# A change to a kernel

A Trainium2 kernel in Tile. Each change is traced through the code before it is run; then its result is given, and at the end why.

## The inputs

From the reference program:

~~~python
D_MODEL = 1024
BATCH = 1
SEQ = 256
DEPTH = 1
PLE_DIM = 256
N_DIFF_HEADS = 8
DIFF_HEAD_DIM = 64
DIFF_V_DIM = 2 * DIFF_HEAD_DIM
N_RET_HEADS = 4
RET_KEY_DIM = 128
RET_VAL_DIM = 2 * RET_KEY_DIM
D_FF = 4 * D_MODEL
Q_BLOCK = 128
RET_CHUNK = 128
EPS = 1e-6
DIFF_QK_W = N_DIFF_HEADS * 2 * DIFF_HEAD_DIM
DIFF_V_W = N_DIFF_HEADS * DIFF_V_DIM
RET_QK_W = N_RET_HEADS * RET_KEY_DIM
RET_V_W = N_RET_HEADS * RET_VAL_DIM
IN_SPLITS = (DIFF_QK_W, DIFF_QK_W, DIFF_V_W,
             RET_QK_W, RET_QK_W, RET_V_W, RET_V_W,
             D_MODEL, D_MODEL)
D_IN = sum(IN_SPLITS)
D_MIX = D_MODEL
MLA_HEADS = 8
MLA_NOPE = 64
MLA_ROPE = 32
MLA_V = 64
MLA_Q_RANK = 384
MLA_KV_RANK = 256
ROPE_BASE = 10000.0
MOBA_HEADS = 8
MOBA_HEAD_DIM = 64
MOBA_BLOCK = 256
MOBA_TOPK = 3
D_FF_2 = 2816
FFN_RES = 0.5
NEG_INF = -1e30
IN_SPLITS_2 = (MLA_Q_RANK, MLA_KV_RANK, MLA_ROPE,
             MOBA_HEADS * MOBA_HEAD_DIM, MOBA_HEADS * MOBA_HEAD_DIM, MOBA_HEADS * MOBA_HEAD_DIM)
def setup_inputs(seed=0):
    out = dict(first_inputs(seed))
    for name, value in second_inputs(seed + 1).items():
        if name != "x":
            out[name + "_2"] = value
    return out
def setup_inputs(seed=0):
    import zlib
    import numpy as np
    out = dict(_drawn_inputs(seed))
    spreads = {}
    factors = {'g_mix': 2.747,
     'lam_k1': 4.012,
     'lam_q2': 4.191,
     'g_diff_sub': 6.138,
     'g_ret_sub': 8.0,
     'g_mlp': 3.106,
     'g_ple': 200.0,
     'ffn1_norm_2': 6.52,
     'mix_norm_2': 6.453,
     'mla_q_norm_2': 8.0,
     'mla_kv_norm_2': 8.0,
     'ffn2_norm_2': 7.572,
     'final_norm_2': 20.45}
    for name, (base, spread) in spreads.items():
        noise = np.random.default_rng([zlib.crc32(name.encode()), seed]).standard_normal(out[name].shape)
        drawn = base * np.exp(spread * noise) if base else spread * noise
        out[name] = __import__('jax').numpy.asarray(drawn.astype(out[name].dtype))
    for name, factor in factors.items():
        out[name] = (out[name] * factor).astype(out[name].dtype)
    return out
~~~

## The kernel

This version passes the check below. Parts that the changes do not touch are left out, as marked.

~~~python
import math
from collections import deque
from contextlib import ExitStack
import numpy as np
import concourse.bacc as bacc
import concourse.bass as bass
import concourse.tile as tile
from concourse import mybir
from concourse.bass_utils import run_bass_kernel_spmd
F32 = mybir.dt.float32
F32R = mybir.dt.float32r
I32 = mybir.dt.int32
AF = mybir.ActivationFunctionType
OP = mybir.AluOpType
AX = mybir.AxisListType
S = 256
D = 1024
EPS = 1e-6
BIG = 1e32
LAM_INIT = 0.8 - 0.6 * math.exp(0.0)
SLOPES = [2.0 ** -(h + 1) for h in range(8)]
MLA_SCALE = 96.0 ** -0.5
RET_SCALE = 128.0 ** -0.5
N_RAW = 3
N_HL = 5
N_R = 12
L_PLE = 2
L_MIX = 3
L_FFN = 3
Y1 = 0
Y2 = 2
Y3 = 2
N_WARM = 6
N_L = 4
N_P = 2
N_F = 10
class Pair:
    def __init__(self, hi, lo):
        self.hi, self.lo = hi, lo
class Banks:
    def __init__(self, ps, name):
        self.tiles = [ps.tile([128, 512], F32, name=f"{name}_{b}") for b in range(2)]
    def __getitem__(self, key):
        return self.tiles[key[1]][(key[0],) + key[2:]]
class Net:
    def __init__(self, nc, tc, ctx, I, out):
        self.nc, self.tc, self.I, self.out = nc, tc, I, out
        self.sb = ctx.enter_context(tc.tile_pool(name="sb", bufs=1))
        self.tmp = ctx.enter_context(tc.tile_pool(name="tmp", bufs=2))
        self.ps = ctx.enter_context(tc.tile_pool(name="ps", bufs=1, space=bass.MemoryType.PSUM))
        ctx.enter_context(tc.manual_schedule())
        self.raw = [self.sb.tile([128, 2048], F32, name=f"raw{i}") for i in range(N_RAW)]
        self.wh = [self.sb.tile([128, 1024], F32R, name=f"wh{i}") for i in range(N_HL)]
        self.wl = [self.sb.tile([128, 1024], F32R, name=f"wl{i}") for i in range(N_HL)]
        self.rfree = deque(self.sb.tile([128, 1024], F32R, name=f"r{i}") for i in range(N_R))
        self.ffree = deque(self.sb.tile([128, 1024], F32, name=f"f{i}") for i in range(N_F))
        self.G = [Banks(self.ps, f"g{i}") for i in range(2)]
        self.B01 = Banks(self.ps, "b01")
        self.B2 = self.ps.tile([128, 512], F32, name="b2")
        self.B3 = self.ps.tile([128, 512], F32, name="b3")
        self.ng = 0
        self.nsmall = 0
        self.pieces = []
        self.units = []
        self.queue = deque()
        self.active = []
        self.wait = 0
        self.held = set()
        self.Lfree = deque(self.sb.tile([128, 2, 384], F32, name=f"L{i}") for i in range(N_L))
        self.pfree = deque(self.sb.tile([128, 2, 384], F32, name=f"pT{i}") for i in range(N_P))
    def R(self):
        self.minr = min(getattr(self, "minr", 99), len(self.rfree) - 1)
        return self.rfree.popleft()
    def Fs(self):
        self.minf = min(getattr(self, "minf", 99), len(self.ffree) - 1)
        return self.ffree.popleft()
    def freeR(self, *ts):
        self.rfree.extend(ts)
    def freeF(self, *ts):
        self.ffree.extend(ts)
    def small(self, n, dt=F32):
        self.nsmall += 1
        return self.sb.tile([128, n], dt, name=f"sm{self.nsmall}")
    def few(self, n, dt=F32):
        return self.tmp.tile([128, 8], dt, name="few", tag="few", bufs=96)[:, :n]
    def pair(self, n):
        hs = [self.R() for _ in range((n + 3) // 4)]
        ls = [self.R() for _ in range((n + 3) // 4)]
        p = Pair([hs[t // 4][:, t % 4 * 256:t % 4 * 256 + 256] for t in range(n)],
                 [ls[t // 4][:, t % 4 * 256:t % 4 * 256 + 256] for t in range(n)])
        p.slots = hs + ls
        p.hs, p.ls = hs, ls
        return p
    def mm(self, out, a, b, start, stop):
        self.nc.tensor.matmul(out, a, b, start=start, stop=stop, skip_group_check=True)
    def mm3(self, out, ah, al, bh, bl, start, stop):
        self.mm(out, ah, bh, start, False)
        self.mm(out, ah, bl, False, False)
        self.mm(out, al, bh, False, stop)
    def tr(self, out, a, n=128):
        self.nc.tensor.transpose(out, a, self.ident[:n, :n])
    def act(self, out, a, f=AF.Copy, **k):
        self.nc.scalar.activation(out, a, f, **k)
    def tt(self, out, a, b, op):
        self.nc.vector.tensor_tensor(out, a, b, op=op)
    def ts(self, out, a, s1, s2, op0, op1=None):
        if op1 is None:
            self.nc.vector.tensor_scalar(out, a, s1, None, op0=op0)
        else:
            self.nc.vector.tensor_scalar(out, a, s1, s2, op0=op0, op1=op1)
    def stt(self, out, a, s, b, op0, op1):
        self.nc.vector.scalar_tensor_tensor(out, a, s, b, op0=op0, op1=op1)
    def sub_hi(self, lo, z, hi):
        self.tt(lo, z, hi.bitcast(F32), OP.subtract)
# ... lines 115 to 138 left out
    def piece(self, parts, units):
        p = len(self.pieces)
        self.pieces.append(parts)
        for i, (off, size, u) in enumerate(units):
            u["piece"], u["off"], u["size"] = p, off, size
            u["last"] = i == len(units) - 1
            self.units.append(u)
    def dma_piece(self, p, part=None):
        if p >= len(self.pieces):
            return
        raw = self.raw[p % N_RAW]
        for src, off, a, pitch, c0, n in self.pieces[p]:
            dst = raw[:, off:off + a * pitch].rearrange("p (a b) -> p a b", b=pitch)[:, :, c0:c0 + n]
            k = slice(0, a) if part is None else slice(part * (a // 2), (part + 1) * (a // 2))
            self.nc.sync.dma_start(dst[:, k, :], src[:, k, :])
    def wsrc(self, j):
        u = self.units[j]
        n = u["size"]
        return (self.raw[u["piece"] % N_RAW][:, u["off"]:u["off"] + n],
                self.wh[j % N_HL][:, :n], self.wl[j % N_HL][:, :n])
    def split_hi(self, upto):
        while self.nhi <= min(upto, len(self.units) - 1):
            src, hi, _ = self.wsrc(self.nhi)
            self.act(hi, src)
            self.nhi += 1
    def split_lo(self, upto):
        while self.nlo <= min(upto, len(self.units) - 1):
            src, hi, lo = self.wsrc(self.nlo)
            self.sub_hi(lo, src, hi)
            u = self.units[self.nlo]
            if u["last"]:
                self.dma_piece(u["piece"] + N_RAW)
            self.nlo += 1
    @staticmethod
    def wap(w, r0, nk, c0, n):
        return w[r0:r0 + 128 * nk, c0:c0 + n].rearrange("(k p) n -> p k n", p=128)
    def unit(self, pe, pre=None, post=None):
        return {"pe": pe, "pre": pre, "post": post}
    def run_units(self):
        held = deque()
        for i, u in enumerate(self.units):
            self.at = i
# ... lines 181 to 189 left out
            if u["post"]:
                held.append(u["post"])
            while held and (self.xstat or not getattr(held[0], "scaled", False)):
                held.popleft()()
    def launch(self, gen, gap=1, when=None):
        self.queue.append((gen, gap, when, self.at + 2))
    def step(self):
        for g in list(self.active):
            try:
                next(g)
            except StopIteration:
                self.active.remove(g)
        self.wait -= 1
        while self.queue and self.wait <= 0:
# ... lines 204 to 208 left out
            next(gen)
            self.active.append(gen)
    def now(self, gen):
        self.active.append(gen)
    def want(self, *banks):
        while self.held & set(banks):
            yield
    def get(self, free):
        while not free:
            yield
        return free.popleft()
    def drain(self, cond):
        n = 0
        while not cond():
            self.at += 1
            self.step()
            n += 1
            assert n < 200, "tasks do not end"
        self.drained = getattr(self, "drained", 0) + n
    def ws_pe(self, outs, act, kts, first, last, n=512):
        def pe(hi, lo):
            js, ts = range(len(kts)), range(n // 128)
            for j, t in ([(j, t) for t in ts for j in js] if last else [(j, t) for j in js for t in ts]):
                c = slice(j * n + t * 128, j * n + t * 128 + 128)
                a, kt = act(), kts[j]
                self.mm3(outs()[t], hi[:, c], lo[:, c], a.hi[kt], a.lo[kt],
                         first and j == 0 and t % 2 == 0, last and j == len(kts) - 1)
        return pe
    def as_pe(self, outs, act, kts, n, first, last, blocks=(0, 1)):
        def pe(hi, lo):
            a = act()
            for j, kt in enumerate(kts):
                for b in blocks:
                    t = slice(b * 128, b * 128 + 128)
                    c = slice(j * n, j * n + n)
                    o = outs()[b]
                    self.mm(o, a.hi[kt][:, t], hi[:, c], first and j == 0, False)
                    self.mm(o, a.hi[kt][:, t], lo[:, c], False, False)
                    self.mm(o, a.lo[kt][:, t], hi[:, c], False, last and j == len(kts) - 1)
        return pe
    def gemm(self, w, act, c0, kind, post, kts=range(8), r0=0, pre=None, n=512, scaled=False, per=None, halves=False):
        kts = list(kts)
        st = {}
        def begin():
            if pre:
                pre()
            st["g"] = self.G[self.ng % 2]
            self.ng += 1
        def outs():
            g = st["g"]
            if kind == "ws":
                return [g[:, t // 2, t % 2 * 256:t % 2 * 256 + 256] for t in range(4)]
            return [g[:, b, :n] for b in range(2)]
        def end():
            post(st["g"])
        end.scaled = scaled
        if halves:
            for h in range(2):
                def outs2(h=h):
                    return [st["g"][:, h, t * 256:t * 256 + 256] for t in range(2)]
                def end2(h=h):
                    post(st["g"], h)
                end2.scaled = scaled
                us = []
                for i in range(2):
                    f = self.ws_pe(outs2, act, kts[4 * i:4 * i + 4], i == 0, i == 1, 256)
                    us.append((1024 * i, 1024, self.unit(f, begin if h == i == 0 else None, end2 if i else None)))
                self.piece([(self.wap(w, r0 + 128 * kts[0], 8, c0 + 256 * h, 256), 0, 8, 256, 0, 256)], us)
            return
        per = per or (2 if n > 256 else 4)
        units = []
        for i in range(0, len(kts), per):
            ks = kts[i:i + per]
            first, last = i == 0, i + per >= len(kts)
            f = (self.ws_pe(outs, act, ks, first, last) if kind == "ws"
                 else self.as_pe(outs, act, ks, n, first, last))
            units.append((ks, self.unit(f, begin if first else None, end if last else None)))
        for i in range(0, len(units), 2):
            two = units[i:i + 2]
            ks = [k for u in two for k in u[0]]
            us, off = [], 0
            for kk, u in two:
                us.append((off, len(kk) * n, u))
                off += len(kk) * n
            self.piece([(self.wap(w, r0 + 128 * ks[0], len(ks), c0, n), 0, len(ks), n, 0, n)], us)
    def prologue(self):
        nc, sb, I = self.nc, self.sb, self.I
        x = I["x"]
        xt = [self.Fs(), self.Fs()]
        def load_x(h):
            for b in range(2):
                c = slice(h * 512, h * 512 + 512)
                nc.sync.dma_start(xt[b][:, c], x[0, b * 128:b * 128 + 128, c])
# ... lines 302 to 305 left out
        rows0 = sb.tile([8, 128], F32, name="rows0")
        rows = sb.tile([62, 128], F32, name="rows")
        def load_gain(name, n, dst):
            nc.sync.dma_start(dst, bass.AP(tensor=I[name].tensor, offset=I[name].offset, ap=[[128, n], [1, 128]]))
# ... lines 310 to 325 left out
        self.ones = sb.tile([128, 128], F32, name="ones")
        nc.gpsimd.memset(self.ones, 1.0)
        self.ident = sb.tile([128, 128], F32, name="ident")
# ... lines 329 to 331 left out
        self.g = sb.tile([128, 70], F32, name="gains")
        self.rb = sb.tile([128, 256], F32, name="rb")
        self.rb1 = sb.tile([128, 256], F32, name="rb1")
        self.diag = sb.tile([128, 2, 128], F32, name="diag")
        self.acc = [sb.tile([128, 256], F32, name=f"acc{i}") for i in range(2)]
# ... lines 337 to 340 left out
        gm = self.gc("g_mix")
        banks = [self.B01[:, 0], self.B01[:, 1], self.B2, self.B3] + [self.G[1][:, i % 2, i // 2 * 256:] for i in range(4)]
        def warm(n):
            for _ in range(n):
                self.mm(self.G[0][:, 0, 0:128], self.ones, self.ones, True, True)
        def transposes(ts):
            for t in ts:
                for b in range(2):
                    self.tr(banks[t][:, b * 128:b * 128 + 128], xt[b][:, t * 128:t * 128 + 128])
        warm(4)
        transposes(range(2))
        nc.tensor.transpose(self.B3[:, 504:512], rows0, self.ident[:8, :8])
        self.act(self.g[:, 0:8], self.B3[:, 504:512])
        transposes(range(2, 4))
        transposes(range(4, 8))
# ... lines 356 to 364 left out
        def stats():
            yield
            for i in range(2):
                x1 = self.xT[1].rearrange("p (a b c) -> p a b c", b=2, c=256)[:, :, i, :]
                self.act(x1, self.G[1][:, i].rearrange("p (a c) -> p a c", c=256))
            junk = self.Fs()
            ss, ms = self.few(2), self.few(2)
            self.act(junk, xt[0], AF.Square, accum_out=ss[:, 0:1])
            yield
            self.act(junk, xt[1], AF.Square, accum_out=ss[:, 1:2])
            yield
            self.ts(ms, ss, 1.0 / D, EPS, OP.mult, OP.add)
            self.rsqrt(ms, 2, self.r)
            self.make_diag()
            self.freeF(junk, *xt)
            for t in range(4):
                self.act(self.xtile(t), banks[t][:, 0:256])
# ... lines 382 to 393 left out
    def gc(self, name):
        r0 = self.gcol[name][0]
        return lambda t: self.g[:, r0 + t:r0 + t + 1]
    def rest_of_prologue(self):
        nc, sb, I = self.nc, self.sb, self.I
        s1, s2 = self.Fs(), self.Fs()
        self.dm = sb.tile([128, 384], F32, name="dm")
# ... lines 401 to 409 left out
        self.pt = sb.tile([128, 2, 256], F32, name="p_tok")
# ... lines 411 to 423 left out
        self.tt(lp, lv[:, 0::2, :], lv[:, 1::2, :], OP.mult)
        nc.vector.tensor_reduce(ls, lp, axis=AX.X, op=OP.add)
        le = self.few(2)
        self.act(le, ls, AF.Exp)
# ... lines 428 to 436 left out
        self.decay = sb.tile([128, 4, 384], F32, name="decay")
# ... lines 438 to 441 left out
    def positions(self):
        nc, sb = self.nc, self.sb
        f = self.Fs()
        posr, pk, neg = f.bitcast(I32)[:, 0:256], f[:, 256:512], f[:, 512:896]
        posc, pq = self.few(2, I32), self.small(2)
        P = self.I["positions_2"]
# ... lines 448 to 451 left out
        yield
        nc.vector.tensor_copy(pq, posc)
        nc.vector.tensor_copy(pk, posr)
        self.dm2, self.mask = self.decay[:, 0, :], self.decay[:, 1, :]
        for c, k, b in ((slice(0, 128), slice(0, 128), 0), (slice(128, 384), slice(0, 256), 1)):
# ... lines 457 to 477 left out
        self.CC = sb.tile([128, 2, 32], F32, name="rope_cos")
        self.SS = sb.tile([128, 2, 32], F32, name="rope_sin")
# ... lines 480 to 487 left out
    def causal(self, t, fill):
        for c in (slice(0, 128), slice(256, 384)):
            self.nc.gpsimd.affine_select(t[:, c], t[:, c], pattern=[[-1, 128]], compare_op=OP.is_ge, fill=fill,
                                         base=0, channel_multiplier=1)
    def make_diag(self, r=None):
        r = self.r if r is None else r
        for b in range(2):
            self.ts(self.diag[:, b, :], self.ident, r[:, b:b + 1], None, OP.mult)
    def bcast(self, rb):
        self.mm(self.B3[:, 256:512], self.ones, self.diag.rearrange("p a b -> p (a b)"), True, True)
        self.act(rb, self.B3[:, 256:512])
    def mean_sq(self, a, o):
        for b in range(2):
            self.mm(o[:, b:b + 1], a[:, b * 128:b * 128 + 128], self.mean_col, True, True)
# ... lines 502 to 520 left out
    def add_up(self, a, cs):
        for i, c in enumerate(cs[1:]):
            self.nc.gpsimd.tensor_tensor(a, a if i else cs[0], c, op=OP.add)
    def chain(self, ts, weighted=False, late=2):
# ... lines 525 to 527 left out
        for _ in range(late):
            yield
        yield from self.want("B3")
        o, ms = self.B3[:, 0:4], self.few(4)
        for i in range(2 if weighted else 1):
            self.mean_sq(self.acc[i], o[:, 2 * i:2 * i + 2])
# ... lines 534 to 541 left out
        yield
        yield from self.want("B3")
        self.bcast(self.rb)
        self.xstat = True
        if weighted:
            self.make_diag(self.r1)
            yield
            yield
            yield from self.want("B3")
            self.bcast(self.rb1)
            gf = self.gc("g_final")
# ... lines 553 to 558 left out
    def xtile(self, t):
        return self.xT[t // 4][:, t % 4 * 256:t % 4 * 256 + 256]
# ... lines 561 to 574 left out
    def group_tiles(c, h=None):
        return range(4 * c, 4 * c + 4) if h is None else range(4 * c + 2 * h, 4 * c + 2 * h + 2)
    def drop_x(self):
        if self.xn.slots:
            self.freeR(*self.xn.slots)
            self.xn.slots = []
    def lo_x(self, t, g):
        self.stt(self.nx.lo[t], self.xtile(t), g(t), self.nx.hi[t].bitcast(F32), OP.mult, OP.subtract)
    def rb2(self, rb=None):
        rb = self.rb if rb is None else rb
        return rb[:, None, :].to_broadcast([128, 2, 256])
    @staticmethod
    def v2(ap):
        return ap.rearrange("p (a b) -> p a b", b=256)
    def split2(self, zs, hi, lo):
        for _ in self.split2_later(zs, hi, lo):
            pass
    def split2_later(self, zs, hi, lo):
        cs = [slice(0, 512), slice(512, 1024)]
        for z, c in zip(zs, cs):
            self.act(hi[:, c], z)
        yield
        for z, c in zip(zs, cs):
            self.sub_hi(lo[:, c], z, hi[:, c])
    def ev_rows(self, g, scale=None):
        f = self.Fs()
        for b in range(2):
            z = self.v2(f[:, b * 512:b * 512 + 512])
            if scale is None:
                self.tt(z, self.v2(g[:, b]), self.rb2(), OP.mult)
            else:
                self.stt(z, self.v2(g[:, b]), scale, self.rb2(), OP.mult, OP.mult)
        return f
    def ev_tok(self, g, f=AF.Copy):
        s = self.Fs()
        for b in range(2):
            self.act(s[:, b * 512:b * 512 + 512], g[:, b], f, scale=self.r[:, b:b + 1])
        return s
    def block1_mix(self):
        w = self.I["w_in"][0]
        X = lambda: self.xn
        self.qa, self.ka, self.va = {}, {}, {}
        def qk(dst, key, c0, scale=None):
            def post(g):
                dst[key] = self.ev_rows(g, scale)
            self.gemm(w, X, c0, "ws", post, scaled=True)
        def vv(dst, key, c0, after=None):
            def post(g):
                dst[key] = self.ev_tok(g)
                if after:
                    after()
            self.gemm(w, X, c0, "as", post, scaled=True)
# ... lines 627 to 637 left out
        def heads(i):
            def go():
                self.dY[i] = self.Fs()
                if i == 0:
                    self.ya, self.yr = self.pair(8), self.pair(8)
                for l in range(4):
                    self.launch(self.diff_head(i, l), 3)
                self.launch(self.diff_norm(i), 1, lambda: self.dn[i] == 4)
            return go
# ... lines 647 to 652 left out
        def rets():
            for c in range(2):
                self.rY[c] = self.Fs()
            for h in range(4):
                self.launch(self.ret_head(h), 2)
            self.launch(self.ret_norm(), 1, lambda: self.rn == 4 and len(self.rg) == 2)
        vv(self.ret, "v1", 4608, rets)
        def gr(c):
            def post(g):
                self.rg[c] = self.ev_tok(g, AF.Silu)
            self.gemm(w, X, 5120 + 512 * c, "as", post)
# ... lines 664 to 668 left out
        def gate(key, c0, drop=False):
            def sigmoid(f):
                self.act(f, f, AF.Sigmoid)
                yield
            def post(g):
                self.gate[key] = self.ev_rows(g)
                self.now(sigmoid(self.gate[key]))
                if drop:
                    self.drop_x()
            self.gemm(w, X, c0, "ws", post)
# ... lines 679 to 683 left out
        def post_r(c):
            def post(g):
                f = self.gate["r", c]
                for b in range(2):
                    s = slice(b * 512, b * 512 + 512)
                    self.tt(f[:, s], f[:, s], g[:, b], OP.mult)
            return post
        def post_a(c):
            def post(g):
                f, a = self.gate["r", c], self.gate["a", c]
                hi, lo = self.mix.hs[c], self.mix.ls[c]
                for b in range(2):
                    s = slice(b * 512, b * 512 + 512)
                    self.tt(a[:, s], a[:, s], g[:, b], OP.mult)
                    self.tt(a[:, s], a[:, s], f[:, s], OP.add)
                self.split2([a[:, 0:512], a[:, 512:1024]], hi, lo)
                self.freeF(f, a)
                if c == 1:
                    self.freeR(*self.ya.slots, *self.yr.slots)
            return post
        def need(cond):
            return lambda: self.drain(cond)
        for c in range(2):
            self.gemm(self.I["w_branch_ret"][0], yr, 512 * c, "ws", post_r(c), pre=need(lambda: self.rfin))
        def need_a():
            self.drain(lambda: self.dfin[0] and self.dfin[1])
            if not hasattr(self, "mix"):
                self.mix = self.pair(8)
        for c in range(2):
            self.gemm(self.I["w_branch_diff"][0], ya, 512 * c, "ws", post_a(c), pre=need_a)
        def post_o(c):
            def post(g, h=None):
                def add(t):
                    i = t % 4
                    self.tt(self.xtile(t), self.xtile(t), g[:, i // 2, i % 2 * 256:i % 2 * 256 + 256], OP.add)
                ts = self.group_tiles(c, h)
                self.new_x(ts, add, self.gc("g_mlp"))
                if ts[-1] == 7:
                    self.freeR(*self.mix.slots)
                self.now(self.chain(ts))
            return post
        for c in range(2):
            self.gemm(self.I["w_out"][0], lambda: self.mix, 512 * c, "ws", post_o(c), halves=c == 1)
    def scores(self, q, k):
        for e in range(2):
            self.mm(self.B01[:, e, 0:128], q[e][:, 0:128], k[e][:, 0:128], True, True)
        for e in range(2):
            self.mm(self.B01[:, e, 128:384], q[e][:, 128:256], k[e], True, True)
    def softmax(self, logits, L):
        logits(L)
        nm, s, rs = self.few(4), self.few(4), self.few(4)
        for b, c in ((0, slice(0, 128)), (1, slice(128, 384))):
            self.nc.vector.tensor_reduce(nm[:, 2 * b:2 * b + 2], L[:, :, c], axis=AX.X, op=OP.max, negate=True)
        yield
        for b, c in ((0, slice(0, 128)), (1, slice(128, 384))):
# ... lines 739 to 741 left out
        yield
        self.nc.vector.reciprocal(rs, s)
        return rs
    def probsT(self, ps, src, dst):
        for i in range(3):
            self.tr(ps[:, i * 128:i * 128 + 128], src[:, i * 128:i * 128 + 128])
        self.act(dst, ps[:, 0:384])
    def values(self, o, n, pT, v):
        for qb, ks in ((0, (0,)), (1, (0, 1))):
            for kb in ks:
                t = slice(qb * 128, qb * 128 + 128) if kb == 0 else slice(256, 384)
                self.mm(o[:, qb * n:qb * n + n], pT[:, t], v(kb), kb == 0, kb == qb)
    def diff_head(self, i, l):
        h = 4 * i + l
        c = slice(l * 256, l * 256 + 256)
        rows = (slice(0, 64), slice(64, 128))
        L = yield from self.get(self.Lfree)
        yield from self.want("B01")
        self.scores([self.qa[i][r, c] for r in rows], [self.ka[i][r, c] for r in rows])
        def logits(L):
            for e in range(2):
                self.stt(L[:, e], self.dm, -SLOPES[h], self.B01[:, e, 0:384], OP.mult, OP.add)
        rs = yield from self.softmax(logits, L)
        rl = self.few(2)
        self.ts(rl, rs[:, 1::2], self.lam[:, 0:1], None, OP.mult)
        for b, cc in ((0, slice(0, 128)), (1, slice(128, 384))):
            self.ts(L[:, 1, cc], L[:, 1, cc], rl[:, b:b + 1], None, OP.mult)
            self.stt(L[:, 0, cc], L[:, 0, cc], rs[:, 2 * b:2 * b + 1], L[:, 1, cc], OP.mult, OP.subtract)
        yield
        yield
        pT = yield from self.get(self.pfree)
        yield from self.want("B2")
        self.probsT(self.B2, L[:, 0], pT[:, 0])
        self.Lfree.append(L)
        yield
        yield from self.want("B3")
        o = self.B3[:, 0:256]
        self.values(o, 128, pT[:, 0], lambda kb: self.va[i][:, kb * 512 + l * 128:kb * 512 + l * 128 + 128])
        self.pfree.append(pT)
        Y = self.dY[i][:, c]
        self.act(Y, o)
        junk = self.tmp.tile([128, 256], F32, name="jk", tag="jk", bufs=2)
        for b in range(2):
            bs = slice(b * 128, b * 128 + 128)
            self.act(junk[:, bs], Y[:, bs], AF.Square, accum_out=self.dss[i][:, 2 * l + b:2 * l + b + 1])
        self.dn[i] += 1
    def split_rows(self, o, g, hi, lo):
        for a, gc, h in zip(o, g, hi):
            self.act(h, a, scale=gc)
        yield
        for a, gc, h, l in zip(o, g, hi, lo):
            self.stt(l, a, gc, h.bitcast(F32), OP.mult, OP.subtract)
    def diff_norm(self, i):
        self.freeF(self.qa[i], self.ka[i], self.va[i])
        ms = self.few(8)
        self.ts(ms, self.dss[i], 1.0 / 128, EPS, OP.mult, OP.add)
        r = self.rsqrt(ms, 8, self.dss[i])
        yield
        Y = self.dY[i]
        for l in range(4):
            for b in range(2):
                s = Y[:, l * 256 + b * 128:l * 256 + b * 128 + 128]
                self.ts(s, s, r[:, 2 * l + b:2 * l + b + 1], None, OP.mult)
        yield
        yield
        for p in range(2):
            yield from self.want("B2")
            self.held.add("B2")
            for l in (2 * p, 2 * p + 1):
                for b in range(2):
                    self.tr(self.B2[:, l % 2 * 256 + b * 128:l % 2 * 256 + b * 128 + 128],
                            Y[:, l * 256 + b * 128:l * 256 + b * 128 + 128])
            t = 4 * i + 2 * p
            yield from self.split_rows([self.B2[:, 0:256], self.B2[:, 256:512]], [self.gd[:, 0:1]] * 2,
                                       self.ya.hi[t:t + 2], self.ya.lo[t:t + 2])
            self.held.remove("B2")
            yield
        self.freeF(Y)
        self.dfin[i] = True
    def ret_head(self, h):
        c = slice(h * 256, h * 256 + 256)
        q, k = self.ret["q"][:, c], self.ret["k"][:, c]
        p = self.B2
        pT = yield from self.get(self.pfree)
        yield from self.want("B2")
        self.mm(p[:, 0:256], k[:, 0:128], q, True, True)
        self.mm(p[:, 256:384], k[:, 128:256], q[:, 128:256], True, True)
        self.stt(pT[:, 0], p[:, 0:384], RET_SCALE, self.decay[:, h, :], OP.mult, OP.mult)
        yield
        yield
        yield from self.want("B3")
        o = self.B3
        v = self.ret[f"v{h // 2}"]
        self.values(o, 256, pT[:, 0], lambda kb: v[:, kb * 512 + h % 2 * 256:kb * 512 + h % 2 * 256 + 256])
        self.pfree.append(pT)
        Y = self.rY[h // 2][:, h % 2 * 512:h % 2 * 512 + 512]
        self.act(Y, o)
        junk = self.tmp.tile([128, 256], F32, name="jk", tag="jk", bufs=2)
        for b in range(2):
            self.act(junk, Y[:, b * 256:b * 256 + 256], AF.Square, accum_out=self.rss[:, 2 * h + b:2 * h + b + 1])
        self.rn += 1
    def ret_norm(self):
        self.freeF(*self.ret.values())
        ms = self.few(8)
        self.ts(ms, self.rss, 1.0 / 256, EPS, OP.mult, OP.add)
        r = self.rsqrt(ms, 8, self.rss)
        yield
        def scale(h):
            for b in range(2):
                s = self.rY[h // 2][:, h % 2 * 512 + b * 256:h % 2 * 512 + b * 256 + 256]
                g = self.rg[h // 2][:, b * 512 + h % 2 * 256:b * 512 + h % 2 * 256 + 256]
                self.stt(s, s, r[:, 2 * h + b:2 * h + b + 1], g, OP.mult, OP.mult)
        scale(0)
        yield
        gr = self.gc("g_ret_sub")
        for h in range(4):
            if h < 3:
                scale(h + 1)
            yield from self.want("B3")
            self.held.add("B3")
            Y = self.rY[h // 2][:, h % 2 * 512:h % 2 * 512 + 512]
            o = [self.B3[:, j * 256:j * 256 + 256] for j in range(2)]
            for j in range(2):
                for b in range(2):
                    self.tr(o[j][:, b * 128:b * 128 + 128], Y[:, b * 256 + j * 128:b * 256 + j * 128 + 128])
            yield from self.split_rows(o, [gr(2 * h), gr(2 * h + 1)], self.yr.hi[2 * h:2 * h + 2],
                                       self.yr.lo[2 * h:2 * h + 2])
            self.held.remove("B3")
            yield
        self.freeF(*self.rY.values(), *self.rg.values())
        self.rfin = True
    def down_tiles(self):
        return [self.B01[:, t // 2, t % 2 * 256:t % 2 * 256 + 256] for t in range(4)] + \
               [(self.B2, self.B3)[t // 2][:, t % 2 * 256:t % 2 * 256 + 256] for t in range(4)]
    def down(self, w, i, r0, act, nk, first, last, post):
        for c in range(2):
            us = []
            if last and c == 1 and nk == 4:
                for h in range(2):
                    f = self.ws_pe(lambda h=h: self.down_tiles()[4 + 2 * h:6 + 2 * h], act, range(4), first, last, 256)
                    us.append((h * 1024, 1024, self.unit(f, None, lambda h=h: post(1, h))))
                self.piece([(self.wap(w, r0, nk, 512 + 256 * h, 256), 1024 * h, nk, 256, 0, 256) for h in range(2)], us)
                continue
            for j in range(0, nk, 2):
                f = self.ws_pe(lambda c=c: self.down_tiles()[4 * c:4 * c + 4], act, [j, j + 1],
                               first and j == 0, last and j + 2 == nk)
                p = (lambda c=c: post(c)) if j + 2 == nk else None
                us.append((j * 512, 1024, self.unit(f, None, p)))
            self.piece([(self.wap(w, r0, nk, 512 * c, 512), 0, nk, 512, 0, 512)], us)
    def split_free(self, f, hh):
        yield from self.split2_later([f[:, 0:512], f[:, 512:1024]], hh.hs[0], hh.ls[0])
        self.freeF(f)
# ... lines 894 to 896 left out
        def up(i):
            def post(g):
                hh = self.h[i] = self.pair(4)
                f = self.ev_rows(g)
                zs = [f[:, 0:512], f[:, 512:1024]]
                for z in zs:
                    self.stt(z, z, 0.0, z, OP.max, OP.mult)
                self.now(self.split_free(f, hh))
            self.gemm(w1, lambda: self.xn, 512 * i, "ws", post, scaled=True)
        def dn(i):
            def post(c, h=None):
                if c == 1 and h != 0:
                    self.freeR(*self.h[i].slots)
                if i == 7:
                    tiles = self.down_tiles()
                    ts = self.group_tiles(c, h)
                    self.new_x(ts, lambda t: self.tt(self.xtile(t), self.xtile(t), tiles[t], OP.add), self.gc("g_ple"))
                    self.now(self.chain(ts))
            self.down(w2, i, 512 * i, lambda: self.h[i], 4, i == 0, i == 7, post)
# ... lines 916 to 923 left out
    def also(f, g):
        def both():
            if f:
                f()
            g()
        return both
    def side_of_ffn(self):
        self.now(self.p_split())
        self.now(self.positions())
    def p_split(self):
        slot = self.R()
        self.pp = Pair([slot[:, 0:256], slot[:, 256:512]], [slot[:, 512:768], slot[:, 768:1024]])
        self.pp_slot = slot
        g = self.G[self.ng % 2]
        self.ng += 1
        for j in range(2):
            for b in range(2):
                self.tr(g[:, 0, j * 256 + b * 128:j * 256 + b * 128 + 128], self.pt[:, b, j * 128:j * 128 + 128])
        self.act(slot[:, 0:512], g[:, 0])
        yield
        self.sub_hi(slot[:, 512:1024], g[:, 0], slot[:, 0:512])
    def ple(self):
        self.pw = {}
        def post_p(c):
            def post(g):
                f = self.pw[c] = self.Fs()
                for b in range(2):
                    self.act(f[:, b * 512:b * 512 + 512], g[:, b])
                if c == 1:
                    self.freeR(self.pp_slot)
            return post
# ... lines 955 to 966 left out
                def add(t):
                    if t % 2 == 0:
                        b = t % 4 // 2
                        self.tt(sg[b], sg[b], f[:, b * 512:b * 512 + 512], OP.mult)
                        x = self.xT[c][:, b * 512:b * 512 + 512]
                        self.tt(x, x, sg[b], OP.add)
# ... lines 973 to 981 left out
    def swiglu(self, pre, g_next, final=False):
# ... lines 983 to 985 left out
        def silu(f, n=1024):
            self.act(f[:, 0:n], f[:, 0:n], AF.Silu)
            yield
            for c in range(0, n, 512):
                self.tt(self.v2(f[:, c:c + 512]), self.v2(f[:, c:c + 512]), self.rb2(), OP.mult)
        def gate(i):
            def post(g):
                f = sg[i] = self.ev_rows(g)
                self.now(silu(f))
            self.gemm(wg, lambda: self.xn, 512 * i, "ws", post, scaled=True)
        def up(i):
            def post(g):
                hh = self.h[i] = self.pair(4)
                f = sg[i]
                for b in range(2):
                    s = slice(b * 512, b * 512 + 512)
                    self.tt(f[:, s], f[:, s], g[:, b], OP.mult)
                self.now(self.split_free(f, hh))
            self.gemm(wu, lambda: self.xn, 512 * i, "ws", post)
        def both():
            st = {}
            def begin():
                st["g"] = self.G[self.ng % 2]
                self.ng += 1
            def outs():
                return [st["g"][:, t // 2, t % 2 * 256:t % 2 * 256 + 256] for t in range(4)]
            def post():
                self.now(later(st["g"]))
            def later(g):
                hh = self.h[5] = self.pair(2)
                f = self.Fs()
                self.tt(self.v2(f[:, 0:512]), self.v2(g[:, 0]), self.rb2(), OP.mult)
                yield
                yield from silu(f, 512)
                self.tt(f[:, 0:512], f[:, 0:512], g[:, 1], OP.mult)
                yield
                self.act(hh.hs[0][:, 0:512], f[:, 0:512])
                yield
                self.sub_hi(hh.ls[0][:, 0:512], f[:, 0:512], hh.hs[0][:, 0:512])
                self.freeF(f)
            for i in range(2):
                us = []
                for j in range(2):
                    k = 4 * i + 2 * j
                    f = self.ws_pe(outs, lambda: self.xn, [k, k + 1], k == 0, k == 6)
                    us.append((j * 1024, 1024, self.unit(f, begin if k == 0 else None, post if k == 6 else None)))
                self.piece([(self.wap(wg, 512 * i, 4, 2560, 256), 0, 4, 512, 0, 256),
                            (self.wap(wu, 512 * i, 4, 2560, 256), 0, 4, 512, 256, 256)], us)
# ... lines 1034 to 1037 left out
            def post(c):
                if c == 1:
                    self.freeR(*self.h[i].slots)
                if i == 5:
                    assert self.x1_done
                    tiles = self.down_tiles()
                    for ts in [range(4)] if c == 0 else [range(4, 6), range(6, 8)]:
                        self.new_x(ts, lambda t: self.stt(self.xtile(t), tiles[t], 0.5, self.xtile(t), OP.mult, OP.add),
                                   self.gc(g_next))
                        self.now(self.chain(ts, late=L_MIX))
# ... lines 1048 to 1057 left out
    def down_final(self, wd, i, nk):
        def outs(c):
            return lambda: [self.B01[:, c, :], (self.B2, self.B3)[c]]
        if i < 5:
            for c in range(2):
                us = []
                for j in range(0, nk, 2):
# ... lines 1065 to 1068 left out
                    p = (lambda: self.freeR(*self.h[i].slots)) if i < 4 and c == 1 and j + 2 == nk else None
                    us.append((j * 512, 1024, self.unit(f, None, p)))
                self.piece([(self.wap(wd, 512 * i, nk, 512 * c, 512), 0, nk, 512, 0, 512)], us)
            return
        self.put_off = [[], []]
        def fin():
            self.fss = self.small(4)
            for c in range(2):
                self.finish(0, c)
            for c in range(2):
                for f, hi, lo in self.put_off[c]:
                    f(hi, lo)
                self.finish(1, c)
# ... lines 1082 to 1084 left out
    def first_block(self, outs, i, kts, c):
        def pe(hi, lo):
            self.as_pe(outs, lambda: self.h[i], kts, 512, False, i == 5, (0,))(hi, lo)
            self.put_off[c].append((self.as_pe(outs, lambda: self.h[i], kts, 512, False, i == 5, (1,)), hi, lo))
        return pe
    def finish(self, b, c):
        f, ss = self.xtok[b], self.fss[:, 2 * b + c:2 * b + c + 1]
        cs = [slice(0, 512), slice(512, 1024)]
        s = cs[c]
        o = self.B01[:, c, :] if b == 0 else (self.B2, self.B3)[c]
        self.stt(f[:, s], o, 0.5, f[:, s], OP.mult, OP.add)
        self.act(self.xsq[:, s], f[:, s], AF.Square, accum_out=ss)
# ... lines 1097 to 1108 left out
        def put_out():
            self.stt(f[:, s], f[:, s], r, self.grow[:, s], OP.mult, OP.mult)
            self.nc.sync.dma_start(self.out[0, rows, s], f[:, s])
# ... lines 1112 to 1134 left out
    def block2_mix(self):
        w = self.I["w_in_2"][0]
        X = lambda: self.xn
# ... lines 1138 to 1142 left out
        def post_c(c):
            def post(g):
                for b in range(2):
                    if c == 0:
                        self.cF[b] = self.Fs()
                    self.act(self.cF[b][:, c * 336:c * 336 + 336], g[:, b, 0:336])
                if c == 1:
                    self.now(self.latents())
            return post
# ... lines 1152 to 1154 left out
        def uq(i):
            def post(g):
                f = self.mla["qF", i] = self.Fs()
                for b in range(2):
                    self.act(f[:, b * 384:b * 384 + 384], g[:, b, 0:384], scale=self.rq[:, b:b + 1])
                self.now(self.rope(f))
            self.gemm(wq, lambda: self.cq, 384 * i, "as", post, kts=range(3), n=384,
                      pre=lambda: self.drain(lambda: self.latent))
        def ukv(i):
            def post(g):
# ... lines 1165 to 1167 left out
                for b in range(2):
# ... lines 1169 to 1173 left out
                    self.act(v, kv[:, :, 64:128], scale=self.rkv[:, b:b + 1])
                    self.nc.vector.tensor_copy(fk[:, :, 64:96], self.kr[:, b, None, :].to_broadcast([128, 4, 32]))
                if i == 1:
                    self.freeR(*self.cT)
# ... lines 1178 to 1180 left out
        def moba():
            for j in range(4):
                self.launch(self.attn_pair(j, "moba"))
        def post_m(key, scale):
            def post(g):
                self.m[key] = self.ev_rows(g, scale)
                if key == "k":
                    moba()
            return post
        def post_mv(g):
            self.drop_x()
            self.m["v"] = self.ev_tok(g)
# ... lines 1193 to 1203 left out
            def begin():
                if k == 0:
                    for c in range(2):
                        st[c] = self.G[self.ng % 2]
                        self.ng += 1
                self.drain(lambda: (("mla", "moba")[k // 4], k % 4) in self.adone)
            def pe(hi, lo):
                o = self.oT[k // 4]
                for t in range(8):
                    c, p = slice(t * 128, t * 128 + 128), st[t // 4][:, t % 4 // 2, t % 2 * 256:t % 2 * 256 + 256]
                    self.mm3(p, hi[:, c], lo[:, c], o.hi[k % 4], o.lo[k % 4], k == 0 and t % 2 == 0, k == 7)
            def post():
                for c in range(2):
                    self.post_o2(c, st[c])
# ... lines 1218 to 1221 left out
    def post_o2(self, c, g):
        def add(t):
            i = t % 4
            self.tt(self.xtile(t), self.xtile(t), g[:, i // 2, i % 2 * 256:i % 2 * 256 + 256], OP.add)
        for ts in [range(4)] if c == 0 else [range(4, 6), range(6, 8)]:
            self.new_x(ts, add, self.gc("ffn2_norm_2"))
            self.now(self.chain(ts, late=L_FFN))
        if c == 1:
            self.freeR(*self.oT[0].slots, *self.oT[1].slots)
            self.now(self.x_tokens())
    def latents(self):
        ss, ms = self.few(4), self.few(4)
        junk = self.Fs()
        for b in range(2):
            self.act(junk[:, 0:384], self.cF[b][:, 0:384], AF.Square, scale=self.r[:, b:b + 1], accum_out=ss[:, b:b + 1])
            self.act(junk[:, 384:640], self.cF[b][:, 384:640], AF.Square, scale=self.r[:, b:b + 1],
                     accum_out=ss[:, 2 + b:3 + b])
        yield
# ... lines 1240 to 1244 left out
        def tiles(ts, o, bank):
            yield from self.want(bank)
            self.held.add(bank)
            for t, p in zip(ts, o):
                for b in range(2):
                    self.tr(p[:, b * 128:b * 128 + 128], self.cF[b][:, t * 128:t * 128 + 128])
            yield from self.split_rows(o, [gs[t] for t in ts], [his[t] for t in ts], [los[t] for t in ts])
            self.held.remove(bank)
        yield from tiles((0, 1), [self.B2[:, 0:256], self.B2[:, 256:512]], "B2")
        self.ts(ms[:, 0:2], ss[:, 0:2], 1.0 / 384, EPS, OP.mult, OP.add)
# ... lines 1255 to 1259 left out
        self.cq, self.ckv = Pair(his[:3], los[:3]), Pair(his[3:], los[3:])
        yield from tiles((2, 3), [self.B3[:, 0:256], self.B3[:, 256:512]], "B3")
        yield from tiles((4,), [self.B01[:, 0, 0:256]], "B01")
        self.latent = True
        yield
        kr = self.kr = self.sb.tile([128, 2, 32], F32, name="kr")
        t1, t2 = (junk[:, i:i + 64].rearrange("p (b c) -> p b c", c=32) for i in (0, 64))
        for b in range(2):
            self.ts(t1[:, b], self.cF[b][:, 640:672], self.r[:, b:b + 1], None, OP.mult)
# ... lines 1269 to 1271 left out
        self.tt(kr, t1, t2, OP.add)
        self.freeF(junk, *self.cF.values())
    def rope(self, f):
        t = self.tmp.tile([128, 4, 32], F32, name="rt", tag="rt")
        for b in range(2):
            v = f[:, b * 384:b * 384 + 384].rearrange("p (h c) -> p h c", c=96)
            x, x1, x2 = v[:, :, 64:96], v[:, :, 64:80], v[:, :, 80:96]
            C = self.CC[:, b, None, :].to_broadcast([128, 4, 32])
# ... lines 1280 to 1286 left out
    def attn_pair(self, j, kind):
        if kind == "mla":
            qf, kf = self.mla["qF", j // 2], self.mla["kF", j // 2]
            T = self.Fs()
            yield from self.want("B2", "B3")
            for e in range(2):
                p = (self.B2, self.B3)[e]
                for i, f in enumerate((qf, kf)):
                    for b in range(2):
                        c = b * 384 + (j % 2 * 2 + e) * 96
                        self.tr(p[0:96, i * 256 + b * 128:i * 256 + b * 128 + 128], f[:, c:c + 96])
                self.act(T[0:96, e * 512:e * 512 + 512], p[0:96, :])
            yield
            if j % 2:
                self.freeF(qf, kf)
            q, k = ([T[0:96, e * 512 + i:e * 512 + i + 256] for e in range(2)] for i in (0, 256))
            v, key = self.mla["v"], 0
            def logits(L):
                for e in range(2):
                    self.stt(L[:, e], self.B01[:, e, 0:384], MLA_SCALE, self.mask, OP.mult, OP.add)
        else:
            c = slice(j * 256, j * 256 + 256)
            rows = (slice(0, 64), slice(64, 128))
            q, k = ([self.m[n][r, c] for r in rows] for n in "qk")
            v, key = None, 1
            def logits(L):
                for e in range(2):
                    self.stt(L[:, e], self.dm2, -SLOPES[2 * j + e], self.B01[:, e, 0:384], OP.mult, OP.add)
        L = yield from self.get(self.Lfree)
        yield from self.want("B01")
        self.scores(q, k)
        if kind == "mla":
            self.freeF(T)
        rs = yield from self.softmax(logits, L)
        for _ in range(Y1):
            yield
        pT = yield from self.get(self.pfree)
        while v is None:
            v = self.m.get("v")
            if v is None:
                yield
        yield from self.want("B2", "B3")
        for e in range(2):
            self.probsT((self.B2, self.B3)[e], L[:, e], pT[:, e])
        self.Lfree.append(L)
        for _ in range(Y2):
            yield
        if key not in self.oT:
            self.oT[key] = self.pair(4)
        o = self.oT[key]
        yield from self.want("B2")
        p = self.B2[:, 0:256].rearrange("p (b e d) -> p b e d", e=2, d=64)
        for b, ks in ((0, (0,)), (1, (0, 1))):
            for e in range(2):
                for kb in ks:
                    t = slice(b * 128, b * 128 + 128) if kb == 0 else slice(256, 384)
                    self.mm(p[:, b, e], pT[:, e, t], v[:, kb * 512 + j * 128 + e * 64:kb * 512 + j * 128 + e * 64 + 64],
                            b == e == kb == 0, kb == b)
        self.pfree.append(pT)
        y = self.tmp.tile([128, 256], F32, name="jk", tag="jk", bufs=2)
        self.tt(y.rearrange("p (n d) -> p n d", d=64), self.B2[:, 0:256].rearrange("p (n d) -> p n d", d=64),
                rs[:, :, None].to_broadcast([128, 4, 64]), OP.mult)
        for _ in range(Y3):
            yield
        yield from self.want("B3")
        self.held.add("B3")
        z = self.B3[:, 0:256]
        for b in range(2):
            self.tr(z[:, b * 128:b * 128 + 128], y[:, b * 128:b * 128 + 128])
        self.act(o.hi[j], z)
        yield
        self.sub_hi(o.lo[j], z, o.hi[j])
        self.held.remove("B3")
        self.adone.add((kind, j))
        if kind == "mla":
            self.mla["n"] += 1
            if self.mla["n"] == 4:
                self.freeF(self.mla["v"])
        else:
            self.nmo += 1
            if self.nmo == 4:
                self.freeF(*self.m.values())
    def build(self):
        self.oT = {}
        self.block1_mix()
        self.relu_ffn()
        self.ple()
        self.swiglu("ffn1", "mix_norm_2")
        self.block2_mix()
        self.swiglu("ffn2", None, final=True)
        self.prologue()
        self.run_units()
NAMES = [
    "x", "p", "g_mix", "w_in", "lam_q1", "lam_k1", "lam_q2", "lam_k2", "g_diff_sub", "g_ret_sub", "w_branch_diff",
    "w_branch_ret", "w_out", "g_mlp", "w_ff1", "w_ff2", "g_ple", "w_ple_gate", "w_ple", "g_final", "positions_2",
    "ffn1_norm_2", "ffn1_w_gate_2", "ffn1_w_up_2", "ffn1_w_down_2", "mix_norm_2", "w_in_2", "mla_q_norm_2",
    "mla_w_uq_2", "mla_kv_norm_2", "mla_w_ukv_2", "w_out_2", "ffn2_norm_2", "ffn2_w_gate_2", "ffn2_w_up_2",
    "ffn2_w_down_2", "final_norm_2"]
def build(nc, tc, I, out):
    with ExitStack() as ctx:
        Net(nc, tc, ctx, I, out).build()
def kernel(**inputs):
    nc = bacc.Bacc("TRN2", target_bir_lowering=False, num_devices=1)
    arrays, aps = {}, {}
    for name in NAMES:
        a = np.ascontiguousarray(inputs[name])
        arrays[f"in_{name}"] = a
        aps[name] = nc.dram_tensor(f"in_{name}", a.shape, mybir.dt.from_np(a.dtype), kind="ExternalInput").ap()
    out = nc.dram_tensor("out", (1, S, D), F32, kind="ExternalOutput").ap()
    with tile.TileContext(nc) as tc:
        build(nc, tc, aps, out)
    r = run_bass_kernel_spmd(nc, [arrays], core_ids=[0])
    return r.results[0]["out"]
~~~

## The check

Each version is built for the chip and then run in the instruction-level simulator with its race detector on. The run must end, and the outputs must be finite and agree with the reference within bounds. A version can fail by a data race, a semaphore race, a deadlock, NaN or inf, wrong values, a read of memory that it has not written, or a refusal by the build. The simulator fills memory that was never written with NaN and refuses most reads of bytes that still belong to an earlier tile. Tile gives a tile its slot at its first write; tiles of one tag take their slots in the order in which the code first writes them, while other ready work may be reordered; a deadlock over slots is found when the kernel is built.

## Change 1, to the kernel above

~~~diff
--- before.py
+++ after.py
@@ -28,8 +28,10 @@
 L_MIX = 3
 L_FFN = 3
 Y1 = 0
-Y2 = 2
+Y2 = 1
 Y3 = 2
+HD = 1
+N_Y = 2
 N_WARM = 6
 N_L = 4
 N_P = 2
@@ -67,6 +69,7 @@
         self.wait = 0
         self.held = set()
         self.Lfree = deque(self.sb.tile([128, 2, 384], F32, name=f"L{i}") for i in range(N_L))
+        self.yfree = deque(self.sb.tile([128, 256], F32, name=f"y{i}") for i in range(N_Y))
         self.pfree = deque(self.sb.tile([128, 2, 384], F32, name=f"pT{i}") for i in range(N_P))
     def R(self):
         self.minr = min(getattr(self, "minr", 99), len(self.rfree) - 1)
@@ -780,7 +783,7 @@
         self.pfree.append(pT)
         Y = self.dY[i][:, c]
         self.act(Y, o)
-        junk = self.tmp.tile([128, 256], F32, name="jk", tag="jk", bufs=2)
+        junk = self.tmp.tile([128, 256], F32, name="jk", tag="jk", bufs=1)
         for b in range(2):
             bs = slice(b * 128, b * 128 + 128)
             self.act(junk[:, bs], Y[:, bs], AF.Square, accum_out=self.dss[i][:, 2 * l + b:2 * l + b + 1])
@@ -836,7 +839,7 @@
         self.pfree.append(pT)
         Y = self.rY[h // 2][:, h % 2 * 512:h % 2 * 512 + 512]
         self.act(Y, o)
-        junk = self.tmp.tile([128, 256], F32, name="jk", tag="jk", bufs=2)
+        junk = self.tmp.tile([128, 256], F32, name="jk", tag="jk", bufs=1)
         for b in range(2):
             self.act(junk, Y[:, b * 256:b * 256 + 256], AF.Square, accum_out=self.rss[:, 2 * h + b:2 * h + b + 1])
         self.rn += 1
@@ -1334,6 +1337,7 @@
         if key not in self.oT:
             self.oT[key] = self.pair(4)
         o = self.oT[key]
+        y = yield from self.get(self.yfree)
         yield from self.want("B2")
         p = self.B2[:, 0:256].rearrange("p (b e d) -> p b e d", e=2, d=64)
         for b, ks in ((0, (0,)), (1, (0, 1))):
@@ -1343,20 +1347,23 @@
                     self.mm(p[:, b, e], pT[:, e, t], v[:, kb * 512 + j * 128 + e * 64:kb * 512 + j * 128 + e * 64 + 64],
                             b == e == kb == 0, kb == b)
         self.pfree.append(pT)
-        y = self.tmp.tile([128, 256], F32, name="jk", tag="jk", bufs=2)
         self.tt(y.rearrange("p (n d) -> p n d", d=64), self.B2[:, 0:256].rearrange("p (n d) -> p n d", d=64),
                 rs[:, :, None].to_broadcast([128, 4, 64]), OP.mult)
         for _ in range(Y3):
             yield
         yield from self.want("B3")
-        self.held.add("B3")
         z = self.B3[:, 0:256]
         for b in range(2):
             self.tr(z[:, b * 128:b * 128 + 128], y[:, b * 128:b * 128 + 128])
-        self.act(o.hi[j], z)
-        yield
+        self.yfree.append(y)
+        if HD:
+            self.nc.vector.tensor_copy(o.hi[j], z)
+        else:
+            self.held.add("B3")
+            self.act(o.hi[j], z)
+            yield
+            self.held.remove("B3")
         self.sub_hi(o.lo[j], z, o.hi[j])
-        self.held.remove("B3")
         self.adone.add((kind, j))
         if kind == "mla":
             self.mla["n"] += 1
~~~

### Trace

1. The diff, hunk by hunk.
   - Constants: `Y2` goes from 2 to 1, and `HD = 1` and `N_Y = 2` are new.
   - `Net.__init__`: `self.yfree` holds two SBUF tiles y0 and y1, `[128, 256]` F32, in pool `sb`.
   - `diff_head` and `ret_head`: tag `jk` in pool `tmp` goes from `bufs=2` to `bufs=1`.
   - `attn_pair`: y comes from `get(self.yfree)` before `want("B2")`, no longer from tag `jk`.
   - `attn_pair` tail: y is returned after the transposes. `nc.vector.tensor_copy(o.hi[j], z)` replaces the ScalarE copy. The hold on B3 and its yield are gone from the live branch.

2. Space. Two y tiles add 2 × 1024 = 2048 bytes per partition, and `jk` drops one slot of 1024 bytes. Net growth is 1024 bytes.
   - The large printed pools are raw 24576, wh and wl 40960, r 49152, f 40960, L 12288 and pT 6144. Their sum is 174080.
   - The printed smaller tiles, such as decay 6144, few 3072 and acc 2048, stay well below the remaining room of about 208 KiB. Some tiles are allocated in lines left out, so the total cannot be formed. Growth of 1 KiB is small.
   - PSUM is unchanged at 8 banks: G 4, B01 2, B2 and B3.

3. `jk` with one slot: can a head need two live junk tiles?
   - In `diff_head` the tile is created, both `self.act(junk[:, bs], ...)` follow without a yield, and nothing touches junk afterwards. In `ret_head` both Squares write all of junk, also without a yield.
   - Head 0's two accessors are therefore traced before head 1's first write. That write waits for accessors earlier on the same ScalarE queue, so no cycle of slots forms.
   - The old long-lived user of the tag was y in `attn_pair`, which crossed the two Y3 yields. With one slot it would have mattered, but it has left the tag. No other printed user of `jk` remains.

4. y through its life: who writes it before it is read? `self.tt(y.rearrange("p (n d) -> p n d", d=64), ...)` writes 4 × 64 = 256 columns on 128 partitions. The transposes read `y[:, 0:128]` and `y[:, 128:256]`, so all read bytes are written. The write is in VectorE from one PSUM input (B2) and the SBUF operand rs, which is legal.

5. Reuse of y. Pair 0 takes y0, pair 1 takes y1, and pair 2 takes y0 once `self.yfree.append(y)` has run.
   - The append follows both `self.tr` calls in trace order. Pair 2's `tt` into y0 is a write after reads by TensorE on the same tile, for which Tile generates the wait.
   - Each y is overwritten in full, so no stale half remains.

6. Can `get(self.yfree)` starve or wedge a drain? A holder of y needs B2, then two yields, then B3. It needs neither L nor pT nor R.
   - Printed holders of B2 or B3 (`diff_norm`, `ret_norm`, `tiles`) hold only across the yield in `split_rows` and then remove the bank; none of them needs y.
   - With gap 1: pair 0 takes y at step s, pair 1 at s+1, and pair 0 returns it at s+2. The active list is walked oldest first, so pair 2 at s+2 finds one free.
   - If it is delayed, pair 2 still holds its pT. The two y holders have already returned theirs through `self.pfree.append(pT)`, so there is no circular wait. A few extra steps are far from 200.

7. `Y2 = 1`: does the shorter gap read pT before it is written? The yields only place instructions in the traced order. `probsT` writes `pT[:, e]` over all 384 columns, and `values`-like matmuls read `pT[:, e, t]`; Tile carries that ScalarE to TensorE dependence. The shorter gap costs stall time at most.

8. An earlier `self.pair(4)` could find `rfree` empty. It takes (4+3)//4 = 1 hi and 1 lo slot, so oT[0] and oT[1] take 4 of 12.
   - xn as eight tiles takes 4. The latent hi and lo hold five 256-column tiles each, which need 2 + 2 slots if packed in fours (the allocation line is left out).
   - 4 + 4 + 4 = 12 with nothing freed. The moba pair also waits for `self.m.get("v")`, set after `self.drop_x()`. The shift of one step does not exceed the pool.

9. `tensor_copy(o.hi[j], z)`: z is B3 F32, and o.hi[j] is a 256-column F32R slice in SBUF. VectorE may read PSUM and write SBUF.
   - Does it still form a rounded hi? The output has dtype F32R, the same as VectorE's existing `sub_hi` output. VectorE computes in fp32, as the Trainium skill's VectorE page gives, and converts at its output.
   - `sub_hi(o.lo[j], z, o.hi[j])` subtracts whatever hi bytes were stored, so hi + lo stays z to the same accuracy as with the ScalarE copy.

10. Neighbours on VectorE: `sub_hi` follows the copy at once and reads what it wrote. The Trainium skill's VectorE page warns that the DRAIN does not protect such a same-engine read, and that a semaphore is needed. Here the write and read name the same tile, and Tile tracks that dependence with its own waits. The two SBUF/PSUM inputs of the subtract include only one from PSUM.

11. The hold on B3 is removed. Could another task write B3 between the transposes and `sub_hi`? `want("B3")` resolves, then `tr`, `tr`, `tensor_copy` and `sub_hi` are traced with no yield. A next user of B3 is traced later and waits on VectorE's reads of the tile. The `held.add` and `held.remove` pair sits wholly in the `else`, so no stale name stays in `held`.

12. B2: matmuls with `b == e == kb == 0` as start and the `tt` read are still traced together, after `want("B2")`. The `get` yields before that want, so it cannot separate the accumulation group.

13. `adone`, `freeF(self.mla["v"])` and `freeF(*self.m.values())` come a step earlier. Both halves of o are traced before `adone.add`, and v, q and k have no later reader in the task. When the fourth pair arrives, the other three have passed their last use because the counter increments at each task's end. A freed F slot is the same tile, so a later write is ordered behind those reads.

14. rs from `few`: the tag has 96 slots, and rs lives one step less, plus any y wait, before `tt`. Step 6 bounds that wait to a few steps, so 96 allocations do not pass.

15. Weighing: no step reached a fault. The riskiest new access is VectorE's copy into F32R `o.hi[j]`, followed by the subtract on the same engine. It closes on `self.sub_hi(o.lo[j], z, o.hi[j])` using the stored hi, with Tile's wait between them. The residual doubt is in unprinted allocations and users of `jk`. The forecast is a pass.

Verdict before the run: it passes the check (chance of passing: 88 in 100).

### Result

The version passed the check.

## Why change 1 passed

A near version deadlocked:

~~~text
DeadlockException: Deadlock detected!
Tile jk_7879 (needed by I-7880, InstTensorTensor from kernel.py::105) is waiting for a slot of tag 'jk' (without tag= or offset=, a tile's tag is its name) of pool 'tmp' (bufs=2); all of that tag's slots are held by jk_7820, jk_7828.
If the tiles on a line above must be live at the same time, raise bufs= for their tag or give some of them another tag.
  line 1396, in kernel: with tile.TileContext(nc) as tc:
~~~

From that version to this one:

~~~diff
--- before.py
+++ after.py
@@ -28,7 +28,9 @@
 L_MIX = 3
 L_FFN = 3
-Y1 = 2
+Y1 = 0
 Y2 = 1
 Y3 = 2
+HD = 1
+N_Y = 2
 N_WARM = 6
 N_L = 4
@@ -68,4 +70,5 @@
         self.held = set()
         self.Lfree = deque(self.sb.tile([128, 2, 384], F32, name=f"L{i}") for i in range(N_L))
+        self.yfree = deque(self.sb.tile([128, 256], F32, name=f"y{i}") for i in range(N_Y))
         self.pfree = deque(self.sb.tile([128, 2, 384], F32, name=f"pT{i}") for i in range(N_P))
     def R(self):
@@ -781,5 +784,5 @@
         Y = self.dY[i][:, c]
         self.act(Y, o)
-        junk = self.tmp.tile([128, 256], F32, name="jk", tag="jk", bufs=2)
+        junk = self.tmp.tile([128, 256], F32, name="jk", tag="jk", bufs=1)
         for b in range(2):
             bs = slice(b * 128, b * 128 + 128)
@@ -837,5 +840,5 @@
         Y = self.rY[h // 2][:, h % 2 * 512:h % 2 * 512 + 512]
         self.act(Y, o)
-        junk = self.tmp.tile([128, 256], F32, name="jk", tag="jk", bufs=2)
+        junk = self.tmp.tile([128, 256], F32, name="jk", tag="jk", bufs=1)
         for b in range(2):
             self.act(junk, Y[:, b * 256:b * 256 + 256], AF.Square, accum_out=self.rss[:, 2 * h + b:2 * h + b + 1])
@@ -1335,4 +1338,5 @@
             self.oT[key] = self.pair(4)
         o = self.oT[key]
+        y = yield from self.get(self.yfree)
         yield from self.want("B2")
         p = self.B2[:, 0:256].rearrange("p (b e d) -> p b e d", e=2, d=64)
@@ -1344,5 +1348,4 @@
                             b == e == kb == 0, kb == b)
         self.pfree.append(pT)
-        y = self.tmp.tile([128, 256], F32, name="jk", tag="jk", bufs=2)
         self.tt(y.rearrange("p (n d) -> p n d", d=64), self.B2[:, 0:256].rearrange("p (n d) -> p n d", d=64),
                 rs[:, :, None].to_broadcast([128, 4, 64]), OP.mult)
@@ -1350,12 +1353,16 @@
             yield
         yield from self.want("B3")
-        self.held.add("B3")
         z = self.B3[:, 0:256]
         for b in range(2):
             self.tr(z[:, b * 128:b * 128 + 128], y[:, b * 128:b * 128 + 128])
-        self.act(o.hi[j], z)
-        yield
+        self.yfree.append(y)
+        if HD:
+            self.nc.vector.tensor_copy(o.hi[j], z)
+        else:
+            self.held.add("B3")
+            self.act(o.hi[j], z)
+            yield
+            self.held.remove("B3")
         self.sub_hi(o.lo[j], z, o.hi[j])
-        self.held.remove("B3")
         self.adone.add((kind, j))
         if kind == "mla":
~~~

The risky place is y in `attn_pair`, written by `self.tt(y.rearrange(...` and read by `self.tr(...)` only after two Y3 yields and `want("B3")`. The code issues instructions in traced order under `tc.manual_schedule()`. If a third y is first written in that order before the transposes that release the first, it holds up everything traced after it on VectorE, and if those transposes wait for any of that, its slot wait cannot be met.

The near version shows this: `jk_7879`, needed by I-7880, an InstTensorTensor, waits while `jk_7820` and `jk_7828` hold both slots of tag `jk` (bufs=2). Likely these are three attention pairs, with the first not yet at its transposes; each pair held B3 across a yield.

Here `y = yield from self.get(self.yfree)` moves the wait into the Python scheduler. A third pair traces no write until `self.yfree.append(y)`, which follows the first holder's transposes. Reuse of y0 or y1 is then an ordinary write after reads, which Tile orders. The live branch also no longer holds B3 across a yield.

Tag `jk` keeps only users with no yield between creation and last access, so bufs=1 is enough. The kernel before change 1 also drew y from `jk` with two slots, and only its spacing (Y1 = 0, Y2 = 2) kept three from overlapping. The rule comes from the message and the code.

On a chip. No chip run of this version is shown, and a pass in the simulator leaves that open.

The trace in hindsight. Steps 3, 5 and 6 decided it: y left `jk`, a y tile returns only after its transposes, and the wait for one is a yield.

Step 6 is false at "The two y holders have already returned theirs": y is taken before `want("B2")`, while `self.pfree.append(pT)` comes after the matmuls, so a holder waiting for B2 still has its pT. No cycle follows, because printed B2 holders need no y.

Step 13 is false at "a step earlier": `Y2` loses one yield and the live branch drops the yield after the copy to `o.hi[j]`, so `adone` and the frees come at least two steps earlier, less any wait for y. Its argument about last readers does not depend on that number.

Step 8 guesses the latent slots from a left-out line, and step 14's count for `few` was never made; the pass settles both for this build. Step 15 ranks the F32R copy as riskiest, though the near version points to the y slots. The space sum of 174080 and the growth of 1024 recount correctly.

To carry over. When generator tasks interleave under a manual schedule and a tile of a tag lives across yields, check that no tile is first written in traced order while all of the tag's `bufs` slots are held by tiles whose last access is traced later; a free list taken by yield and refilled after the last read guarantees this.
